# A change to a kernel

A Trainium2 kernel in Tile. Each change is traced through the code before it is run; then its result is given, and at the end why.

## The inputs

From the reference program:

~~~python
D_MODEL = 1024
BATCH = 1
SEQ = 256
DEPTH = 2
D_SSM = D_MODEL // 2
SSM_GROUP = 16
SSM_GROUPS = D_SSM // SSM_GROUP
SSM_STATE = 64
DT_MIN = 1e-3
DT_MAX = 1e-1
D_ATTN = D_MODEL - D_SSM
HEAD_DIM = 64
N_HEADS = D_ATTN // HEAD_DIM
MOBA_BLOCK = 256
MOBA_TOPK = 3
Q_CHUNK = 32
REL_BUCKETS = 32
REL_MAX_DIST = 128
CONV_WIDTH = 31
D_CONV = D_MODEL
FFN_HIDDEN = 2816
FFN_CONV_WIDTH = 3
N_EVEN = (DEPTH + 1) // 2
N_ODD = DEPTH // 2
EPS = 1e-6
_first_inputs = first_inputs
_narrow_inputs = first_inputs
GRID_W = 64
CTX_LEN = 256
N_MIXERS = 2
N_MLA = (DEPTH + 1) // 2
N_HYENA = DEPTH // 2
MLA_HEADS = 16
QK_NOPE = 64
QK_ROPE = 32
QK_DIM = QK_NOPE + QK_ROPE
V_HEAD = 64
Q_LORA = 512
KV_LORA = 256
ROPE_THETA = 10000.0
Q_BLOCK = 128
HY_BANDS = 16
HY_POS_DIM = 1 + 2 * HY_BANDS
HY_FILTER_HIDDEN = 64
HY_DECAY_SLOW = math.log(100.0) / 1.5
HY_DECAY_FAST = math.log(100.0) / 0.3
HY_FILTER_INIT = 0.02
D_FF = 2816
F32 = jnp.float32
_drawn_inputs = setup_inputs
def setup_inputs(seed=0):
    out = dict(first_inputs(seed))
    for name, value in second_inputs(seed + 1).items():
        if name != "x":
            out[name + "_2"] = value
    return out
def setup_inputs(seed=0):
    import zlib
    import numpy as np
    out = dict(_drawn_inputs(seed))
    spreads = {}
    factors = {'ctx_2': 8.0,
     'c_ctx_2': 8.0,
     'mod_b_2': 8.0,
     'norm_mix_g_2': 8.0,
     'norm_ffn_g_2': 22.964,
     'mla_w_dq_2': 8.0,
     'mla_g_q_2': 8.0,
     'mla_w_uq_2': 8.0,
     'mla_w_dkv_2': 6.514,
     'mla_g_kv_2': 8.0,
     'mla_w_uk_2': 8.0,
     'mla_w_uv_2': 6.418,
     'mla_w_o_2': 6.906,
     'hy_b_in_2': 8.0,
     'hy_conv_b_2': 8.0,
     'hy_f_b1_2': 4.041,
     'hy_f_freq1_2': 8.0,
     'hy_f_b2_2': 3.249,
     'hy_f_freq2_2': 8.0,
     'hy_decay_2': 4.539,
     'hy_b_out_2': 64.0,
     'ffn_conv_b_2': 61.019}
    for name, (base, spread) in spreads.items():
        noise = np.random.default_rng([zlib.crc32(name.encode()), seed]).standard_normal(out[name].shape)
        drawn = base * np.exp(spread * noise) if base else spread * noise
        out[name] = jnp.asarray(drawn.astype(out[name].dtype))
    for name, factor in factors.items():
        out[name] = (out[name] * factor).astype(out[name].dtype)
    return out
~~~

## The kernel

This version passes the check below. Parts that the changes do not touch are left out, as marked.

~~~python
import itertools
import math
from contextlib import ExitStack, contextmanager, nullcontext
from functools import partial
import numpy as np
import concourse.bass as bass
import concourse.tile as tile
from concourse import mybir
F32 = mybir.dt.float32
F32R = mybir.dt.float32r
I32 = mybir.dt.int32
AF = mybir.ActivationFunctionType
# ... lines 13 to 15 left out
P = 128
# ... lines 17 to 22 left out
TWO_PI = 2.0 * math.pi
# ... lines 24 to 38 left out
def constants():
# ... lines 40 to 46 left out
    ang = 2 * np.pi * (((2 * f[:, None] + 1) * t[None, :]) % 1024) / 1024
    c["hy_fre"], c["hy_fim"] = kt(np.cos(ang)), kt(np.sin(ang))
    ang = 2 * np.pi * (((2 * f[:, None] + 1) * (2 * t[None, :128] + 1)) % 2048) / 2048
# ... lines 50 to 54 left out
    ang = 2 * np.pi * (((2 * f[:, None] + 1) * (2 * t[None, :] + 1)) % 1024) / 1024
    cosm, sinm = np.cos(ang), np.sin(ang)
    f, n = np.arange(32), np.arange(32)
    ang = 2 * np.pi * (((2 * f[:, None] + 1) * (2 * n[None, :] + 1)) % 256) / 256
# ... lines 59 to 65 left out
    for n in (256, 64):
        ang = 2 * np.pi * (((2 * np.arange(n // 2)[:, None] + 1) * tau[None, :]) % (2 * n)) / (2 * n)
# ... lines 68 to 72 left out
    wpos = (2.0 * math.pi * np.arange(T, dtype=f32) / T).astype(f32)
# ... lines 74 to 86 left out
    cs, sn = np.cos(an).astype(np.float64).T, np.sin(an).astype(np.float64).T
# ... lines 88 to 121 left out
def pack(inp):
# ... lines 123 to 140 left out
    for nm in ("ssm_a_re", "ssm_a_im"):
        add(nm, i[nm][0].reshape(16, 2, 64).transpose(1, 2, 0).reshape(P, 16))
    ld = np.broadcast_to(i["ssm_log_dt"][0].reshape(16, 2, 1), (16, 2, 64))
    add("ssm_log_dt", ld.transpose(1, 2, 0).reshape(P, 16))
    for nm in ("ssm_b_re", "ssm_b_im"):
        add(nm, i[nm][0].reshape(16, 2, 64, 16).transpose(1, 2, 0, 3).reshape(P, 256))
    for nm in ("ssm_c_re", "ssm_c_im"):
        add(nm, i[nm][0].reshape(16, 2, 16, 64).transpose(1, 3, 0, 2).reshape(P, 256))
# ... lines 149 to 160 left out
    for nm in ("cm_b_in", "cm_dw_b", "cm_ln_g", "cm_ln_b", "cm_b_out"):
        add(nm, col(i[nm][0]))
# ... lines 163 to 181 left out
    for j, nm in enumerate(("hy_f_b1_2", "hy_f_freq1_2", "hy_f_b2_2", "hy_f_freq2_2")):
        h64[:64, j] = h64[64:, j] = i[nm][0]
# ... lines 184 to 236 left out
class Front:
    late, blocks = 5, 12
    def __init__(self, net, x, layer, gain, sh):
        self.net, self.x, self.layer, self.gain, self.sh = net, x, layer, gain, sh
        self.n, self.rest, self.held, self.r = 0, [], [], None
    def chunk(self, k):
# ... lines 243 to 246 left out
        if k == self.late:
# ... lines 248 to 251 left out
            s2 = self.sh[:, :, None].to_broadcast([P, DC, 2])
            net.split(self.zh[:, :, T:], self.zl[:, :, T:], s2)
        for k in ks:
            x, zh, zl = self.x[:, k, :], self.zh[:, k, :T], self.zl[:, k, :T]
            nc.scalar.activation(zh, x, AF.Copy, scale=self.g[:, k : k + 1])
            nc.vector.scalar_tensor_tensor(zl, x, self.g[:, k : k + 1], zh.bitcast(F32), op0=ALU.mult, op1=ALU.subtract)
# ... lines 258 to 269 left out
    def block(self, ps, wh, wl, evac):
# ... lines 271 to 274 left out
        if self.n == 0 or self.n == self.spread:
            with net.tc.issue_after(net.last.ins):
                r = next(self.stats)
# ... lines 278 to 285 left out
        for ps, evac in self.held:
# ... lines 287 to 292 left out
        self.held = []
        ks, self.rest = self.rest[:1], self.rest[1:]
        if ks:
            net.scaled(self.x, ks, self.r, self.g, self.sh, self.hi, self.lo)
class Net:
# ... lines 298 to 309 left out
        self.per = e(tc.tile_pool(name="per", bufs=1, reuse_waits="tile"))
        self.raw = e(tc.tile_pool(name="raw", bufs=5, reuse_waits="tile"))
        self.raws = [(self.raw, "raw")]
        self.mraw = e(tc.tile_pool(name="mraw", bufs=3, reuse_waits="tile"))
        self.hip = e(tc.tile_pool(name="hip", bufs=3, reuse_waits="tile"))
        self.lop = e(tc.tile_pool(name="lop", bufs=3, reuse_waits="tile"))
        self.tmp = e(tc.tile_pool(name="tmp", bufs=3, reuse_waits="tile"))
        self.ps = e(tc.tile_pool(name="ps", bufs=1, reuse_waits="tile", space=bass.MemoryType.PSUM))
        self.dram = e(tc.tile_pool(name="dram", bufs=1, reuse_waits="tile", space=bass.MemoryType.DRAM))
    def parall(self, name):
        t, w = next((t, w) for t, w in zip((self.p0, self.p1, self.p2), self.where) if name in w)
# ... lines 321 to 324 left out
    def banks(self, **rings):
        with self.tc.tile_pool(name="bk", bufs=1, reuse_waits="tile", space=bass.MemoryType.PSUM) as p:
            self.bk = p, rings
            yield
# ... lines 329 to 335 left out
        return self.ps.tile([P, 512], F32, name="sx", tag="sx", bufs=1)
    def t(self, shape, ring, bufs=None, dt=F32, pool=None):
        bufs = bufs or {"e": 4, "n": 5}.get(ring, 3)
# ... lines 339 to 342 left out
    def split(self, hi, lo, src):
        nc = self.nc
        nc.scalar.activation(hi, src, AF.Copy)
        return nc.vector.tensor_tensor(lo, src, hi.bitcast(F32), op=ALU.subtract)
# ... lines 347 to 349 left out
            return self.raw.tile([P, 1024], F32, name="raw")
# ... lines 351 to 353 left out
    def wsplit(self, src):
        nc = self.nc
        _, k, m = src.shape
        raw = self.room()
        nc.sync.dma_start(raw[:, : k * m].rearrange("p (k m) -> p k m", m=m), src)
        hi = self.hip.tile([P, 1024], F32R, name="hi")
# ... lines 360 to 406 left out
    def reduce_arg(self, out, x, shape, name, pool):
# ... lines 408 to 410 left out
        nc.vector.tensor_scalar(k, k, MAGIC, None, op0=ALU.subtract)
# ... lines 412 to 414 left out
        nc.vector.tensor_scalar(out, out, math.pi, -math.pi, op0=ALU.min, op1=ALU.max)
    def row(self, j):
        c = self.per.tile([P, D], F32, name="crow")
        self.nc.sync.dma_start(c, self.d["c_rows"][j : j + 1, :].to_broadcast([P, D]))
        self.nc.scalar.activation(c, c, AF.Silu)
        return c
    def dotted_with(self, layer, a, b, row, out):
        nc = self.nc
        for u in range(a, b):
            w = self.mraw.tile([P, D], F32, name="mraw")
# ... lines 425 to 429 left out
            yield
    def vectors(self, names):
        cs = self.per.tile([P, DC, 43], F32, name="cs")
        self.nc.vector.memset(cs, 0.0)
        for j, nm in enumerate(names):
            self.nc.scalar.activation(cs[:, :, 11 + 12 * j], self.parall(nm), AF.Silu)
        return cs
    def modulation(self, layer, blocks, cs, outs):
# ... lines 438 to 443 left out
        def product(g, wt, src, last=False):
            nc.tensor.matmul(acc[g * 32 : g * 32 + 32, :], wt, src, start=(g not in begun), stop=last)
            begun.add(g)
        n = 0
        for b in blocks:
            for k0 in range(0, 8, 2):
# ... lines 450 to 457 left out
                if k0 % 4 and n < 8 * len(blocks):
                    yield
# ... lines 460 to 466 left out
        for j, out in enumerate(outs):
# ... lines 468 to 472 left out
        yield
# ... lines 474 to 479 left out
    def dot(self):
        if next(self.dots[0][1], self) is self:
# ... lines 482 to 484 left out
    def step(self):
        if next(self.pending[0][1], self) is self:
# ... lines 487 to 500 left out
    def fill(self, n, after=None):
# ... lines 502 to 509 left out
    def behind(self, steps):
        with self.tc.issue_after(self.last.ins):
            return next(steps, steps) is not steps
# ... lines 513 to 517 left out
    def sums(self, st, c0, sq):
        for t in range(2):
            for i, q in enumerate(sq):
# ... lines 521 to 523 left out
    def rsqrt(self, v, n=2):
        nc = self.nc
        y, u = (self.t([P, n], nm + (str(n) if n > 2 else "")) for nm in ("ny", "nu"))
# ... lines 527 to 533 left out
    def spread(self, r, y):
        for t in range(2):
            self.nc.tensor.matmul(r[:, t * P : (t + 1) * P], y[:, t : t + 1].to_broadcast([P, P]), self.ident,
                                  start=True, stop=True)
    def stats(self, sq, dim):
# ... lines 539 to 543 left out
        yield last
        r = self.sx()
        self.spread(r, y)
        yield r[:, :T]
    def rstd(self, sq, dim, before=0, behind=0):
        steps = self.stats(sq, dim)
        self.fill(before, self.last)
        self.fill(behind, next(steps))
        return next(steps)
    def stats2(self, sq, sq2, r1):
# ... lines 554 to 563 left out
        yield None
# ... lines 565 to 568 left out
        yield r[:, :T]
    def sumsq(self, sq, src, k, n, scale=1.0, pool=None):
# ... lines 571 to 573 left out
        nc.scalar.activation(s, src, AF.Square, scale=scale)
# ... lines 575 to 580 left out
    def scaled(self, x, n, r, g, sh, hi, lo):
        nc = self.nc
        for k in range(n) if isinstance(n, int) else n:
            t = self.t([P, T], "n")
            nc.vector.scalar_tensor_tensor(t, x[:, k, :], g[:, k : k + 1], r, op0=ALU.mult, op1=ALU.mult)
            if sh is None:
                last = self.split(hi[:, k, :], lo[:, k, :], t)
            else:
                nc.scalar.activation(hi[:, k, :], t, AF.Identity, bias=sh[:, k : k + 1])
                last = nc.vector.scalar_tensor_tensor(lo[:, k, :], t, sh[:, k : k + 1], hi[:, k, :].bitcast(F32),
                                                      op0=ALU.add, op1=ALU.subtract)
        return last
    def operand(self):
        return (self.per.tile([P, DC, T], F32R, name="hh"), self.per.tile([P, DC, T], F32R, name="hl"))
    def norm(self, x, sq, g, sh, fill, r=None):
        if r is None:
            r = self.rstd(sq, D, *fill)
        hi, lo = self.operand()
        self.scaled(x, DC, r, g, sh, hi, lo)
# ... lines 600 to 618 left out
    def taps(self, z, w, j, b, src, offs):
        nc = self.nc
        nc.scalar.activation(z, src, AF.Identity, bias=b[:, j : j + 1], scale=w[0][:, j : j + 1])
        for k, o in enumerate(offs[1:], 1):
            a, s = (slice(-o, T), slice(0, T + o)) if o < 0 else (slice(0, T - o), slice(o, T))
            nc.vector.scalar_tensor_tensor(z[:, a], src[:, s], w[k][:, j : j + 1], z[:, a], op0=ALU.mult, op1=ALU.add)
    @contextmanager
    def more(self, bufs):
        with self.tc.tile_pool(name="raw2", bufs=bufs, reuse_waits="tile") as p:
            self.raws.append((p, "raw2"))
            self.hold = 5
            yield
            self.raws.pop()
    def down(self, w, hi, lo, evac, every=1.0, then=None, acc=None):
# ... lines 633 to 638 left out
        self.linear(w, range(Front.late, DC), hi, lo, evac, acc=acc)
    def ffn1(self, l, x, hi, lo, g2, sq, sq2=None, pool=None, mid=None, front=None, at={}, then=None):
        nc, d = self.nc, self.d
        with self.tc.tile_pool(name=f"ffn{l}", bufs=1, reuse_waits="tile") as fp:
# ... lines 643 to 663 left out
    def ffn2(self, l, x, hi, lo, g2, sq, mid, front=None):
        nc, d = self.nc, self.d
        with self.tc.tile_pool(name=f"ffn{l + 2}", bufs=1, reuse_waits="tile") as fp:
# ... lines 667 to 686 left out
    def softmax_t(self, s, nk, pth, ptl, qt, pool):
# ... lines 688 to 690 left out
        p = s if pool is None else self.t([P, nk], f"sp{nk}", 2, pool=pool)
# ... lines 692 to 697 left out
        for k in range(nk // P):
            nc.tensor.transpose(tr[:, k * P : (k + 1) * P], p[:, k * P : (k + 1) * P], self.ident)
        v = tr[:, :nk].rearrange("p (k q) -> p k q", q=P)
        self.split(pth[:, : nk // P, qt * P : (qt + 1) * P], ptl[:, : nk // P, qt * P : (qt + 1) * P], v)
    def ssm_params(self, sp, spt):
        nc, d, dram = self.nc, self.d, self.dram
        G = 16
        v = nc.vector
        S = [P, G]
        def small(name):
            return spt.tile(S, F32, name=name)
        are, aim = self.parall("ssm_a_re"), self.parall("ssm_a_im")
# ... lines 710 to 712 left out
        v.tensor_tensor(lr, are, dt, op=ALU.mult)
# ... lines 714 to 716 left out
        sn, cs, ab = small("s_sn"), small("s_cs"), small("s_ab")
        nc.scalar.activation(sn, th, AF.Sin)
        v.scalar_tensor_tensor(ab, th, -1.0, th, op0=ALU.mult, op1=ALU.max)
        v.tensor_scalar(ab, ab, -1.0, math.pi / 2, op0=ALU.mult, op1=ALU.add)
        nc.scalar.activation(cs, ab, AF.Sin)
        pr = sp.tile([P, 14, G], F32, name="pr")
        pi = sp.tile([P, 14, G], F32, name="pi")
        v.memset(pr[:, 0, :], 1.0)
        v.memset(pi[:, 0, :], 0.0)
        v.tensor_tensor(pr[:, 1, :], mag, cs, op=ALU.mult)
        v.tensor_tensor(pi[:, 1, :], mag, sn, op=ALU.mult)
        def cmul(o, n, a, b):
            t1 = self.t([P, 4, G], "s_t1", 1, pool=spt)[:, :n, :]
            br_, bi_ = (q[:, b : b + 1, :].to_broadcast([P, n, G]) for q in (pr, pi))
            ar_, ai_ = pr[:, a : a + n, :], pi[:, a : a + n, :]
            v.tensor_tensor(pr[:, o : o + n, :], ar_, br_, op=ALU.mult)
            v.tensor_tensor(t1, ai_, bi_, op=ALU.mult)
            v.tensor_tensor(pr[:, o : o + n, :], pr[:, o : o + n, :], t1, op=ALU.subtract)
            v.tensor_tensor(pi[:, o : o + n, :], ar_, bi_, op=ALU.mult)
            v.tensor_tensor(t1, ai_, br_, op=ALU.mult)
            v.tensor_tensor(pi[:, o : o + n, :], pi[:, o : o + n, :], t1, op=ALU.add)
# ... lines 738 to 745 left out
        v.tensor_scalar(nr, pr[:, 1, :], 1.0, None, op0=ALU.subtract)
        v.tensor_tensor(den, are, are, op=ALU.mult)
# ... lines 748 to 750 left out
        v.tensor_tensor(cr, nr, are, op=ALU.mult)
        v.tensor_tensor(t, pi[:, 1, :], aim, op=ALU.mult)
        v.tensor_tensor(cr, cr, t, op=ALU.add)
        v.tensor_tensor(cr, cr, den, op=ALU.mult)
        v.tensor_tensor(ci, pi[:, 1, :], are, op=ALU.mult)
        v.tensor_tensor(t, nr, aim, op=ALU.mult)
        v.tensor_tensor(ci, ci, t, op=ALU.subtract)
# ... lines 758 to 760 left out
        bbr = spt.tile([P, G, 32], F32, name="bbr")
        bbi = spt.tile([P, G, 32], F32, name="bbi")
        nc.gpsimd.memset(bbr, 0.0)
        nc.gpsimd.memset(bbi, 0.0)
        bc = lambda a: a[:, :, None].to_broadcast([P, G, 16])
        t2 = self.t([P, G, 16], "s_t2", 1, pool=spt)
        v.tensor_tensor(bbr[:, :, :16], bc(cr), bre, op=ALU.mult)
        v.tensor_tensor(t2, bc(ci), bim, op=ALU.mult)
        v.tensor_tensor(bbr[:, :, :16], bbr[:, :, :16], t2, op=ALU.subtract)
        v.tensor_tensor(bbi[:, :, :16], bc(cr), bim, op=ALU.mult)
        v.tensor_tensor(t2, bc(ci), bre, op=ALU.mult)
        v.tensor_tensor(bbi[:, :, :16], bbi[:, :, :16], t2, op=ALU.add)
        prr = spt.tile([P, 8, G], F32, name="prr")
        pir = spt.tile([P, 8, G], F32, name="pir")
        for k in range(8):
            nc.scalar.activation(prr[:, k, :], pr[:, 7 - k, :], AF.Copy)
            nc.scalar.activation(pir[:, k, :], pi[:, 7 - k, :], AF.Copy)
        qr = sp.tile([P, G, 9, 16], F32, name="qr")
        qi = sp.tile([P, G, 9, 16], F32, name="qi")
        def outer(o1, o2, n, pr, pi, yr, yi, sign, g0):
            gs = slice(g0, g0 + 4)
            sh = [P, 4, n, 16]
            pw = lambda q: q[:, 0:n, gs].rearrange("p n g -> p g n")[:, :, :, None].to_broadcast(sh)
            vv = lambda q: q[:, gs, None, :16].to_broadcast(sh)
            x = self.t([P, 4, 9, 16], "stt", 1, pool=spt)[:, :, :n, :]
            v.tensor_tensor(o1, pw(pr), vv(yr), op=ALU.mult)
            v.tensor_tensor(x, pw(pi), vv(yi), op=ALU.mult)
            v.tensor_tensor(o1, o1, x, op=ALU.subtract)
            v.tensor_tensor(o2, pw(pr), vv(yi), op=ALU.mult)
            v.tensor_tensor(x, pw(pi), vv(yr), op=ALU.mult)
            if sign > 0:
                v.tensor_tensor(o2, o2, x, op=ALU.add)
            else:
                v.scalar_tensor_tensor(o2, o2, -1.0, x, op0=ALU.mult, op1=ALU.subtract)
        tt_ = sp.tile([P, G, 2, 2, 64], F32, name="tt_")
        for g0 in range(0, G, 4):
            yield
            t1 = [self.t([P, 4, 8, 16], f"st1{n}", 2, pool=spt) for n in range(2)]
            outer(t1[0], t1[1], 8, prr, pir, bbr, bbi, 1, g0)
            for n in range(2):
                tr = self.ring("s")
                for g in range(4):
                    nc.tensor.transpose(tr[:, g * P : (g + 1) * P], t1[n][:, g].rearrange("p r h -> p (r h)"), self.ident)
                nc.scalar.activation(tt_[:, g0 : g0 + 4, :, n, :], tr.rearrange("p (g a m) -> p g a m", g=4, a=2), AF.Copy)
        for g0 in range(0, G, 4):
            yield
            outer(qr[:, g0 : g0 + 4], qi[:, g0 : g0 + 4], 9, pr, pi, cre, cim, -1, g0)
        yield
        kt = spt.tile([P, 8, P], F32, name="ktab")
        for par in range(2):
            ps = self.ring("s")
            r = slice(par * 64, par * 64 + 64)
            for s in range(4):
                for q in range(4):
                    gp = 4 * s + q
                    o = ps[q * 32 : q * 32 + 32, s * P : (s + 1) * P]
                    for n, (bb, qq) in enumerate(((bbr, qr), (bbi, qi))):
                        nc.tensor.matmul(o, bb[r, gp, :], qq[r, gp, 0:8, :].rearrange("p r h -> p (r h)"),
                                         start=(n == 0), stop=(n == 1), tile_position=(par * 64, q * 32))
            nc.scalar.activation(kt[:, 4 * par : 4 * par + 4, :].rearrange("p s m -> p (s m)"), ps, AF.Copy)
        dk = spt.tile([P, 8, 16], F32, name="dk")
        i16 = spt.tile([P, 16], F32, name="i16")
        nc.sync.dma_start(i16, d["k_i16"])
        v.tensor_tensor(dk, i16[:, None, :].to_broadcast([P, 8, 16]),
                        self.parall("ssm_dk")[:, :, None].to_broadcast([P, 8, 16]), op=ALU.mult)
        v.tensor_tensor(kt[:, :, 0:16], kt[:, :, 0:16], dk, op=ALU.add)
        kd = dram.tile([8, 4, 16, P], F32, name="kd")
        for q in range(4):
            nc.gpsimd.dma_start(kd[:, q, :, :].rearrange("s h m -> h s m"), kt[q * 32 : q * 32 + 16, :, :])
        kmat = sp.tile([P, 32, P], F32, name="kmat")
        nc.gpsimd.memset(kmat, 0.0)
        for j in range(8):
            nc.gpsimd.dma_start(kmat[j * 16 : j * 16 + 16, :, j * 16 :],
                              kd.rearrange("s q h m -> h (s q) m")[:, :, : (8 - j) * 16])
        self.ssm_t = dict(pr=pr, pi=pi, qr=qr, qi=qi, tt=tt_, kmat=kmat)
        yield
    def ssm_blocks(self, sp, ut):
        nc, v = self.nc, self.nc.vector
        us = sp.tile([P, 8, 8, 16], F32, name="us")
        for j0 in range(0, 8, 4):
            ps = self.ax()
            for j in range(4):
                for q in range(4):
                    nc.tensor.matmul(ps[q * 32 : q * 32 + 32, j * P : (j + 1) * P], ut[:, q, j0 + j :: 8], self.ident,
                                     start=True, stop=True)
            nc.scalar.activation(us[:, :, j0 : j0 + 4, :].rearrange("p s j h -> p j s h"),
                                 ps.rearrange("p (j s h) -> p j s h", j=4, s=8), AF.Copy)
        u2 = sp.tile([P, 8, 4, 32], F32, name="u2")
        for s0 in range(0, 8, 4):
            ps = self.ax()
            for s in range(4):
# ... lines 852 to 858 stand in the diff
        G = 16
        ug = lambda g: u2[:, g % 8, g // 8, :]
        wt = sp.tile([P, 2, 4, P], F32, name="wt", tag="ut")
        for par in range(2):
            ps = self.sx()
            for s in range(4):
                for q in range(4):
                    gp = 4 * s + q
                    nc.tensor.matmul(ps[q * 32 : q * 32 + 32, s * P : (s + 1) * P], ug(2 * gp + par),
                                     t["tt"][:, gp, par].rearrange("p n m -> p (n m)"), start=True, stop=True)
            nc.scalar.activation(wt[:, par].rearrange("p s m -> p (s m)"), ps, AF.Copy)
        X = sp.tile([P, 2, G, 33], F32, name="X")
        v.memset(X[:, :, :, 0:1], 0.0)
        for n in range(2):
            ps = self.sx()
            for par in range(2):
                for s in range(4):
# ... lines 876 to 894 stand in the diff
            s = 1 << k
# ... lines 896 to 901 stand in the diff
        t, X = self.ssm_t, self.ssm_x
        ug = lambda g: u2[:, g % 8, g // 8, :]
        ys = sp.tile([P, 8, 8, 16], F32, name="ys", tag="us")
        for par in range(2):
            ps = self.sx()
            r = slice(par * 64, par * 64 + 64)
            for s in range(4):
                for n in range(3):
                    for q in range(4):
                        gp = 4 * q + s
                        o = ps[q * 32 : q * 32 + 32, s * P : (s + 1) * P]
                        if n == 0:
                            nc.tensor.matmul(o, ug(2 * gp + par), t["kmat"][:, 16 * par + gp, :], start=True, stop=False)
                        else:
                            w = t["qr"] if n == 1 else t["qi"]
                            nc.tensor.matmul(o, X[r, n - 1, gp, 0:32], w[r, gp, 1:9, :].rearrange("p r h -> p (r h)"),
                                             start=False, stop=(n == 2), tile_position=(par * 64, q * 32))
            nc.scalar.activation(ys[:, :, par::2, :], ps.rearrange("p (s i h) -> p i s h", s=4, i=8), AF.Copy)
        y = sp.tile([P, 4, T], F32, name="y", tag="ut")
        yi = y.rearrange("p q (b i) -> p i q b", i=8)
        for i0 in range(0, 8, 4):
            tr = self.sx()
            for i in range(4):
                nc.tensor.transpose(tr[:, i * P : (i + 1) * P], ys[:, i0 + i].rearrange("p s h -> p (s h)"), self.ident)
            nc.scalar.activation(yi[:, i0 : i0 + 4], tr.rearrange("p (i q b) -> p i q b", i=4, q=4), AF.Copy)
        yc = sp.tile([P, 4, T], F32, name="yc", tag="u2")
        yhl = sp.tile([P, 2, 4, T], F32R, name="yhl", tag="kmat")
        yh, yl = yhl[:, 0], yhl[:, 1]
        for c in range(0, 4, 2):
            cc = slice(c, c + 2)
            q = yc[:, cc]
            nc.scalar.activation(q, y[:, cc], AF.Square)
            v.tensor_scalar(q, q, 0.044715, 1.0, op0=ALU.mult, op1=ALU.add)
            v.tensor_tensor(q, q, y[:, cc], op=ALU.mult)
            nc.scalar.activation(q, q, AF.Tanh, scale=math.sqrt(2.0 / math.pi))
            v.scalar_tensor_tensor(q, q, 1.0, y[:, cc], op0=ALU.add, op1=ALU.mult)
            self.split(yh[:, cc], yl[:, cc], q)
        return yc, yh, yl
    def layer_ab(self, x, hi, lo, g1, sq, sp, u2, vals, front):
        nc, d = self.nc, self.d
        v = nc.vector
        with self.tc.tile_pool(name="ab", bufs=1, reuse_waits="tile") as ap, self.banks(mm=2, s=2, ax=1, o=1):
            big = sp.tile([P, 12 * T], F32R, name="at", tag="tt_")
            at = big[:, : 8 * T].rearrange("p (i c t) -> p i c t", i=2, c=4)
            side = [big[:, o * T : o * T + T] for o in range(8, 12)]
            gb = ap.tile([P, 4], F32, name="gb")
            v.tensor_scalar(gb, self.parall("glu_b"), 0.5, None, op0=ALU.mult)
            def qk(c):
                o = [[side[2 * m + i] if c % 2 else self.t([P, T], f"qk{m}{i}", 1, F32R, ap) for i in range(2)] for m in range(2)]
                turned = lambda a: a.rearrange("p (t q) -> p t q", q=P)[:, :, ::-1]
                def evac(m, acc):
                    if m < 8:
                        self.split(*(turned(a) for a in o[0]), acc.rearrange("p (t q) -> p t q", q=P))
                    else:
# ... lines 956 to 965 stand in the diff
                    with self.tc.issue_after(self.last.ins):
                        yc, yh, yl = self.ssm_out(sp, ap, u2)
            ch, cl = self.operand()
            def evac_glu(m, acc):
                th = self.t([P, T], "e")
                nc.scalar.activation(th, acc, AF.Tanh, scale=0.25, bias=gb[:, m : m + 1])
                y = self.t([P, T], "e")
                v.scalar_tensor_tensor(y, th, 1.0, yc[:, m, :], op0=ALU.add, op1=ALU.mult)
                nc.scalar.activation(ch[:, m, :], y, AF.Copy, scale=0.25)
                v.scalar_tensor_tensor(cl[:, m, :], y, 0.25, ch[:, m, :].bitcast(F32), op0=ALU.mult, op1=ALU.subtract)
            self.linear(d["glu_w"], range(4), yh, yl, evac_glu)
            self.need(0)
            part = lambda a, i: lambda k: a[:, k, :] if k < 4 else at[:, i, k - 4, :]
            self.down(d["ab_out"], part(ch, 0), part(cl, 1), self.residual(x, g1, sq, front=front))
    def moba_heads(self, c, qk, vals, at, ap):
        nc = self.nc
        v = nc.vector
        tiles = ((0, P), (P, T))
        bias = [self.bias_rows(2 * c + e, ap) for e in range(2)]
        s = [self.ring("s") for _ in range(2)]
        for qt, (c0, nk) in enumerate(tiles):
            for i, (a, b) in enumerate(((0, 0), (1, 0), (0, 1))):
                for e in range(2):
                    r = slice(e * 64, e * 64 + 64)
                    nc.tensor.matmul(s[e][:, c0 : c0 + nk], qk[0][a][r, qt * P : qt * P + P], qk[1][b][r, :nk],
                                     start=(i == 0), stop=(i == 2))
        pt = []
        for e in range(2):
            sb = self.t([P, 384], "ssb", 3, pool=ap)
            m, sm, ri = (self.t([P, 2], n, 4) for n in ("smax2", "ssum2", "sinv2"))
            for qt, (c0, nk) in enumerate(tiles):
                v.scalar_tensor_tensor(sb[:, c0 : c0 + nk], s[e][:, c0 : c0 + nk], 0.125, bias[e][:, T - nk :],
                                       op0=ALU.mult, op1=ALU.add)
                v.tensor_reduce(m[:, qt : qt + 1], sb[:, c0 : c0 + nk], axis=AX.X, op=ALU.max, negate=True)
                nc.scalar.activation(sb[:, c0 : c0 + nk], sb[:, c0 : c0 + nk], AF.Exp, bias=m[:, qt : qt + 1],
                                     accum_out=sm[:, qt : qt + 1])
            v.reciprocal(ri, sm)
            for qt, (c0, nk) in enumerate(tiles):
                v.tensor_scalar(sb[:, c0 : c0 + nk], sb[:, c0 : c0 + nk], ri[:, qt : qt + 1], None, op0=ALU.mult)
            tr = self.ax()
            for k in range(3):
                nc.tensor.transpose(tr[:, k * P : (k + 1) * P], sb[:, k * P : (k + 1) * P], self.ident)
            p = self.t([P, 384], "pt", 2, pool=ap)
            nc.scalar.activation(p.rearrange("p (k q) -> p k q", q=P)[:, :, ::-1],
                                 tr[:, :384].rearrange("p (k q) -> p k q", q=P), AF.Copy)
            pt.append(p)
        o = self.ring("o")[:, :T]
        for kt, qs, ps in ((0, slice(0, T), slice(0, T)), (1, slice(P, T), slice(T, 384))):
            for e in range(2):
                nc.tensor.matmul(o[e * 64 : e * 64 + 64, qs], vals[:, kt, c * P + e * 64 : c * P + e * 64 + 64], pt[e][:, ps],
                                 start=(kt == 0), stop=(kt == 1))
        self.split(at[:, 0, c, :], at[:, 1, c, :], o)
    def bias_table(self, bp):
        nc, d = self.nc, self.d
        oh = bp.tile([33, 384], F32, name="oh")
        rb = bp.tile([33, 8], F32, name="rb")
        nc.sync.dma_start(oh, d["k_bucket"])
        nc.sync.dma_start(rb, d["relb"])
        ps = self.sx()
        nc.tensor.matmul(ps[:8, :384], rb, oh, start=True, stop=True)
        ln = bp.tile([8, 384], F32, name="ln")
        nc.scalar.activation(ln, ps[:8, :384], AF.Copy)
        self.bd = self.dram.tile([8, 384], F32, name="bd")
        nc.scalar.dma_start(self.bd, ln)
    def bias_rows(self, h, pool):
        t = self.t([P, T], "bias", 3, pool=pool)
        src = self.bd[h]
        ap = bass.AP(tensor=src.tensor, offset=src.offset, ap=[[1, P], [1, T]])
        self.nc.scalar.dma_start(t, ap)
        return t
    def turn_pairs(self, out, j, a, pool):
        nc, v = self.nc, self.nc.vector
        eo = self.t([P, T], "eo", 2, pool=pool)
        v.tensor_tensor(eo[:, :P], a[:, :P], a[:, : P - 1 : -1], op=ALU.add)
        v.tensor_tensor(eo[:, P:], a[:, :P], a[:, : P - 1 : -1], op=ALU.subtract)
        tr = self.ax()
        for t in range(2):
            nc.tensor.transpose(tr[:, t * P : (t + 1) * P], eo[:, t * P : (t + 1) * P], self.ident)
        nc.scalar.activation(out[:, :, j * P : (j + 1) * P], tr[:, :T].rearrange("p (t c) -> p t c", c=P), AF.Copy)
    def cm_filter(self, cp):
# ... lines 1046 to 1056 left out
        yield
# ... lines 1058 to 1064 left out
        yield cf, cg, H
    def layer_cm(self, x, hi, lo, g1, sq, cmf, front):
        nc, d = self.nc, self.d
        v = nc.vector
        with self.tc.tile_pool(name="cm", bufs=1, reuse_waits="tile") as cp:
            cf, cg, H = cmf
            db, db2, bm = (cp.tile([P, n], F32, name=nm) for nm, n in (("cmdb", 8), ("cmdb2", 8), ("cmbm", 1)))
# ... lines 1072 to 1074 left out
            v.tensor_scalar(db, self.parall("cm_dw_b"), bm, None, op0=ALU.subtract)
# ... lines 1076 to 1079 left out
            at = [cp.tile([P, 2, b - a], F32, name=f"cmat{n}") for n, (a, b) in enumerate(cols)]
            au = [cp.tile([P, b - a], F32, name=f"cmau{n}") for n, (a, b) in enumerate(cols)]
            for a in au:
                nc.gpsimd.memset(a, 0.0)
            def pair(j):
# ... lines 1085 to 1087 left out
                def val(m, acc):
# ... lines 1089 to 1095 left out
                    v.tensor_tensor(au[n][:32, cc], at[n][:32, 0, cc], at[n][:32, 1, cc], op=ALU.subtract)
# ... lines 1097 to 1104 left out
            def part(n, a, b):
                s = slice(a, b)
                vr, vi = (self.mm()[:, : b - a] for _ in range(2))
                for i, q in enumerate((vr, vi)):
                    nc.tensor.matmul(q, cf[:, i, :], at[n][:, 1 - i, :], start=True, stop=True)
                for i, p, q, sign in ((0, vr, vi, -1.0), (1, vi, vr, 1.0)):
                    t1 = self.t([P, 512], "dt", 3, pool=cp)[:, : b - a]
                    v.tensor_tensor(Y[:, i, s], H[:, 0, s], p, op=ALU.mult)
                    v.tensor_tensor(t1, H[:, 1, s], q, op=ALU.mult)
                    v.scalar_tensor_tensor(Y[:, i, s], t1, sign, Y[:, i, s], op0=ALU.mult, op1=ALU.add,
                                           accum_out=su[:, i, n : n + 1])
                yield
# ... lines 1117 to 1120 left out
                yield
            parts = [part(n, a, b) for n, (a, b) in enumerate(cols)]
# ... lines 1123 to 1139 left out
            for j in range(8):
# ... lines 1141 to 1149 left out
                v.scalar_tensor_tensor(z[:, j, : P - 1 : -1], ps[:, P:T], db2[:, j : j + 1], od, op0=ALU.add, op1=ALU.subtract)
# ... lines 1151 to 1160 left out
    def kv_latent(self, hi, lo, ckh, ckl, pe, half, kv, pool=None, acc=None):
# ... lines 1162 to 1171 left out
        yield
        stats = self.stats(sq, 256)
        next(stats)
        yield
        self.scaled(kv, 2, next(stats), self.parall("g_kv"), None, ckh[:, :, s], ckl[:, :, s])
        yield
    def ctx_operand(self, cxp, ch, cl, modc):
# ... lines 1179 to 1181 left out
        sh = modc[:, 0:8]
# ... lines 1183 to 1187 left out
        yield
# ... lines 1189 to 1193 left out
        yield
        with self.tc.issue_after(self.last.ins):
            r = next(stats)
        for k in range(DC):
            t = self.t([P, T], "n2", pool=cxp)
            nc.vector.scalar_tensor_tensor(t, cx[k], g[:, k : k + 1], r, op0=ALU.mult, op1=ALU.mult)
            nc.scalar.activation(ch[:, k, :], t, AF.Identity, bias=sh[:, k : k + 1])
            nc.vector.scalar_tensor_tensor(cl[:, k, :], t, sh[:, k : k + 1], ch[:, k, :].bitcast(F32),
                                           op0=ALU.add, op1=ALU.subtract)
        yield
    def layer_mla(self, x, hi, lo, g1, sq, ckh, ckl, pe, final, front):
        nc, d = self.nc, self.d
        v = nc.vector
        with self.tc.tile_pool(name="mla", bufs=1, reuse_waits="tile") as mp:
            turn = itertools.cycle(("mm", "s"))
            both = lambda: self.ring(next(turn))
# ... lines 1210 to 1216 left out
            next(latent)
# ... lines 1218 to 1241 left out
            with self.tc.issue_after(self.last.ins):
                r = next(qst)
# ... lines 1244 to 1265 left out
            def scores(j, qq):
                out = []
                for i in range(2):
                    k = (2 * j + i) % 4
                    for qt in range(2):
# ... lines 1271 to 1275 left out
                        p = self.t([P, 512], "sp", 4, pool=mp)
# ... lines 1277 to 1326 left out
    def hy_filters(self, fp, hp, H):
# ... lines 1328 to 1350 left out
        nc.sync.dma_start(dec, d["hy_decay"].to_broadcast([P, D]))
        v.scalar_tensor_tensor(dec, dec, -1.0, dec, op0=ALU.mult, op1=ALU.max)
        fre, fim = (hp.tile([P, 2, T], F32, name=nm) for nm in ("fre", "fim"))
        nc.sync.dma_start(fre, d["k_hy_fre"])
        nc.sync.dma_start(fim, d["k_hy_fim"])
        yield
        cur, w = z, w1
        for n in range(2):
# ... lines 1359 to 1366 left out
            yield
        net = b
        for t in range(2):
            win = fp.tile([P, D], F32, name="win")
            nc.scalar.activation(win, dec, AF.Exp, scale=tt[:, t : t + 1])
            for n in range(2):
                s = slice(n * 512, n * 512 + 512)
                pf, pb = self.ax(), self.ax()
                for i, q in enumerate((pf, pb)):
# ... lines 1376 to 1382 left out
                v.tensor_tensor(hd[:, t, s], f, b, op=ALU.subtract)
                if t == 0:
                    v.tensor_tensor(hs[:1, 0, s], hs[:1, 0, s], skip[:, s], op=ALU.add)
                yield
        for n in range(2):
            s = slice(n * 512, n * 512 + 512)
            for i, (m, m0, src) in enumerate(((fre, 0, hs), (fre, P, hs), (fim, 0, hd), (fim, P, hd))):
                ps = self.ax()
                for k in range(2):
                    nc.tensor.matmul(ps, m[:, k, m0 : m0 + P], src[:, k, s], start=(k == 0), stop=(k == 1))
                nc.scalar.activation(H[:, i, s], ps, AF.Copy)
                yield
    def layer_hy(self, x, hi, lo, g1, sq, hyp, H, front):
        nc, d = self.nc, self.d
        v = nc.vector
        with self.tc.tile_pool(name="hy", bufs=1, reuse_waits="tile") as hp:
# ... lines 1399 to 1408 left out
            def conv(dst, j, acc):
                z = self.t([P, T], "e")
                nc.scalar.activation(z, acc, AF.Identity, bias=self.par("hy_b_in", j))
                self.taps(dst, w, j, cb, z, (0, -1, 1))
# ... lines 1413 to 1428 left out
            hx = hyf.enter_context(self.tc.tile_pool(name="hx", bufs=1, reuse_waits="tile"))
            x1 = hx.tile([P, 8, T], F32, name="x1")
            Y = hyp.tile([P, 4, D], F32, name="Y", tag="hsd")
            def part(n, f):
# ... lines 1433 to 1437 left out
                for q, a, b, op in ((f, pa, pb, ALU.add), (2 + f, pb, pa, ALU.subtract)):
                    t1 = self.t([P, 512], "dt", 3, pool=hx)
                    v.tensor_tensor(Y[:, q, s], hr, a, op=ALU.mult)
                    v.tensor_tensor(t1, hi_, b, op=ALU.mult)
                    v.tensor_tensor(Y[:, q, s], Y[:, q, s], t1, op=op)
# ... lines 1443 to 1448 left out
            for j in range(8):
# ... lines 1450 to 1458 left out
                v.tensor_tensor(y[:, : P - 1 : -1], pa, od, op=ALU.subtract)
# ... lines 1460 to 1464 left out
    def run(self, out):
        nc, d, per = self.nc, self.d, self.per
# ... lines 1467 to 1472 left out
        cs = self.vectors(("c",))
# ... lines 1474 to 1479 left out
        with self.tc.tile_pool(name="sp", bufs=1, reuse_waits="tile") as sp:
            ut = sp.tile([P, 4, T], F32, name="ut")
            with self.tc.tile_pool(name="spt", bufs=1, reuse_waits="tile") as spt, self.banks(mm=4, ax=1, s=1):
# ... lines 1483 to 1491 left out
                params = self.ssm_params(sp, spt)
                next(params)
                with self.tc.issue_after(self.chain.ins):
                    next(params)
                hi, lo = self.operand()
                g = per.tile([P, DC], F32, name="a00")
                with self.tc.manual_schedule(engines={nc.sync.engine}):
                    for half in range(2):
# ... lines 1500 to 1513 left out
                        with self.tc.issue_after(last.ins):
                            for _ in range((2, 1)[half]):
                                next(params)
                for m in range(4):
                    nc.scalar.activation(ut[:, m, :], acc[m][:, :T], AF.Copy)
                u2 = self.ssm_blocks(sp, ut)
                self.bias_table(spt)
                vals = sp.tile([P, 2, 512], F32, name="vals")
# ... lines 1522 to 1539 left out
            self.layer_ab(x, hi, lo, six(0, 2), sq, sp, u2, vals, f)
# ... lines 1541 to 1553 left out
        def mid():
            self.need(2)
            with self.tc.issue_after(self.last.ins):
                cmf.extend(next(cm))
        self.ffn1(0, x, f, None, six(0, 5), sq, mid=mid, front=f2, at={8: lambda: next(cm)})
# ... lines 1559 to 1573 left out
        with self.tc.tile_pool(name="lat", bufs=1, reuse_waits="tile") as lat:
# ... lines 1575 to 1582 left out
            with self.tc.tile_pool(name="cx", bufs=1, reuse_waits="tile") as cxp:
# ... lines 1584 to 1586 left out
                def context():
# ... lines 1588 to 1591 left out
                    next(latent)
# ... lines 1593 to 1598 left out
                with self.more(4):
                    self.ffn1(1, x, f, None, six(1, 5), sq, sq2, lat, context, f2, {j: lambda: next(ctx) for j in (15, 17, 18)}, latent)
# ... lines 1601 to 1623 left out
        with self.tc.tile_pool(name="hyH", bufs=1, reuse_waits="tile") as hyp:
# ... lines 1625 to 1642 left out
        for k in range(0, DC, 2):
            c = o[:, k : k + 2, :]
            v.tensor_tensor(c, c, r[:, None, :].to_broadcast([P, 2, T]), op=ALU.mult)
# ... lines 1646 to 1661 left out
~~~

## The check

Each version is built for the chip and then run in the instruction-level simulator with its race detector on. The run must end, and the outputs must be finite and agree with the reference within bounds. A version can fail by a data race, a semaphore race, a deadlock, NaN or inf, wrong values, a read of memory that it has not written, or a refusal by the build. The simulator fills memory that was never written with NaN and refuses most reads of bytes that still belong to an earlier tile. Tile gives a tile its slot at its first write; tiles of one tag take their slots in the order in which the code first writes them, while other ready work may be reordered; a deadlock over slots is found when the kernel is built. The race detector takes semaphore waits and drains, with what follows from them, as order. Queue order serves between TensorE's matmuls and transposes, except in the row-tile case below; on another engine it does not order a compute instruction's write after an earlier compute instruction's read, whatever the distance. It also counts as data races, when nothing orders them, two engines on one PSUM bank and 32-partition quadrant, reads included; two matmuls from different row tiles of one tiling mode into one bank and quadrant; and two Pool instructions in which different Q7 cores both read or both write the same 16 partitions, the cores being counted from each operand's start partition. A wait on an engine's compute instruction covers its earlier compute instructions. Most reads of SBUF or PSUM bytes last written under another tensor's name are refused, padding included.

## Change 1, to the kernel above

~~~diff
--- before.py
+++ after.py
@@ -852,7 +852,7 @@
                 nc.tensor.transpose(ps[:, s * P : (s + 1) * P], us[:, s0 + s].rearrange("p j h -> p (j h)"), self.ident)
             nc.scalar.activation(u2[:, s0 : s0 + 4].rearrange("p s q b -> p (s q b)"), ps, AF.Copy)
         return u2
-    def ssm(self, sp, u2):
+    def ssm(self, sp, ap, u2):
         nc, d, dram = self.nc, self.d, self.dram
         v = nc.vector
         t = self.ssm_t
@@ -876,19 +876,21 @@
                     nc.tensor.matmul(ps[par * 64 : par * 64 + 64, s * P : (s + 1) * P],
                                      wt[:, par, s, n * 64 : n * 64 + 64], self.ident, start=True, stop=True)
             nc.scalar.activation(X[:, n, :, 1:], ps.rearrange("p (g b) -> p g b", b=32), AF.Copy)
-        tx = sp.tile([P, 2, 2, G, 8, 3], F32, name="tx", tag="tt_")
+        tx = [sp.tile([P, 1024], F32, name=f"tx{n}", tag=t) for n, t in enumerate(("us", "ut"))]
+        tx = [[a[:, i * 384 : i * 384 + 384].rearrange("p (g m k) -> p g m k", g=G, k=3) for i in range(2)] for a in tx]
         X4 = X[:, :, :, 1:].rearrange("p n g (m i) -> p n g m i", i=4)
         def step(dst, src, k0, nk):
             _, _, _, nm, _ = dst.shape
             sh = [P, G, nm, nk]
             pw = lambda q: q[:, k0 : k0 + nk, :].rearrange("p k g -> p g k")[:, :, None, :]
-            t1, t2 = tx[:, 0, :, :, :nm, :nk], tx[:, 1, :, :, :nm, :nk]
-            for n in range(2):
-                v.tensor_tensor(t1[:, n], src[:, n].to_broadcast(sh), pw(t["pr"]).to_broadcast(sh), op=ALU.mult)
-                v.tensor_tensor(t2[:, n], src[:, 1 - n].to_broadcast(sh), pw(t["pi"]).to_broadcast(sh), op=ALU.mult)
-            for n in range(2):
-                v.tensor_tensor(dst[:, n], dst[:, n], t1[:, n], op=ALU.add)
-                v.tensor_tensor(dst[:, n], dst[:, n], t2[:, n], op=ALU.subtract if n == 0 else ALU.add)
+            for n, e in enumerate((v, nc.gpsimd)):
+                t1, t2 = (a[:, :, :nm, :nk] for a in tx[n])
+                e.tensor_tensor(t1, src[:, n].to_broadcast(sh), pw(t["pr"]).to_broadcast(sh), op=ALU.mult)
+                e.tensor_tensor(t2, src[:, 1 - n].to_broadcast(sh), pw(t["pi"]).to_broadcast(sh), op=ALU.mult)
+                e.tensor_tensor(t1, t1, t2, op=ALU.subtract if n == 0 else ALU.add)
+            for n, e in enumerate((v, nc.gpsimd)):
+                e.tensor_tensor(dst[:, n], dst[:, n], tx[n][0][:, :, :nm, :nk], op=ALU.add)
+        yield
         for i in range(1, 4):
             step(X4[:, :, :, :, i : i + 1], X4[:, :, :, :, i - 1 : i], 8, 1)
         for k in range(3):
@@ -896,6 +898,7 @@
             step(X4[:, :, :, s:, 3:4], X4[:, :, :, : 8 - s, 3:4], 11 + k, 1)
         step(X4[:, :, :, 1:, 0:3], X4[:, :, :, :7, 3:4], 8, 3)
         self.ssm_x = X
+        yield
     def ssm_out(self, sp, ap, u2):
         nc, dram = self.nc, self.dram
         v = nc.vector
@@ -956,10 +959,13 @@
                         self.split(*o[1], acc)
                 self.linear(d["ab_in"], [4 + c, 8 + c], hi, lo, evac)
                 return o
-            self.ssm(sp, u2)
+            states = self.ssm(sp, ap, u2)
+            next(states)
             cur = qk(0)
             for c in range(4):
                 nxt = qk(c + 1) if c < 3 else None
+                if c == 0:
+                    next(states)
                 self.moba_heads(c, cur, vals, at, ap)
                 cur = nxt
                 if c == 1:
~~~

### Trace

1. Hunks in order.
 - `ssm` gains `ap`, which is a parameter only.
 - `tx` was one `[P, 2, 2, G, 8, 3]` tile on tag `tt_`. It becomes two `[P, 1024]` tiles of `sp` on tags `us` and `ut`, each viewed as two `[P, 16, 8, 3]` pieces.
 - `step` splits component n=0 to Vector and n=1 to GpSimd. It combines t1 and t2 first, then adds into `dst`.
 - A `yield` comes before the recurrences and another after `self.ssm_x = X`.
 - `layer_ab` runs the first part before `qk(0)` and the second after `qk(1)`, at c == 0.

2. Python names. `for n, t in enumerate(("us", "ut"))` sits in a list comprehension. Does it replace `t = self.ssm_t`, which `pw(t["pr"])` needs? A comprehension has its own scope, so `t` stays the dictionary. `G = 16` is set above. The generator `(a[:, :, :nm, :nk] for a in tx[n])` is unpacked on the same line, with the current n. Closed.

3. Shapes. Each piece is `i * 384 : i * 384 + 384`: columns 0..383 and 384..767, inside 1024. With g=16 and k=3, m = 384 / 48 = 8. The calls need (nm, nk) = (8,1) three times, then (7,1), (6,1), (4,1), then (7,3). All fit in 8 by 3, and the two pieces are disjoint. `dst.shape` still has five entries, so nm is the fourth. Powers read are index 8, then 11, 12, 13, then 8..10, within 14 rows of `pr` and `pi`.

4. Space. Tag `us` held `us` and `ys`, 8*8*16 = 1024 floats; tag `ut` held `ut`, `wt` and `y`, 1024 floats each. Both new tiles are 1024 floats, so neither tag grows. Tag `tt_` stays at 16*2*2*64 = 4096 floats through `tt_` itself. No growth.

5. Slots on `us`. First writes in code order are `us` (ssm_blocks), `tx0` (second part), `ys` (ssm_out, c == 1). The last printed readers of `us` are the transposes into `ps` that build `u2`, earlier in the code. The last reader of `tx0` is the Vector add of the last step, before `ys` is written. No later part reads `us`. Closed.

6. Slots on `ut`. First writes in order are `ut`, `wt`, `tx1`, `y`. `wt` is read by `wt[:, par, s, n * 64 : n * 64 + 64]`, the X matmuls of the first part. `tx1` is obtained by `sp.tile` before the yield but first written after it, and the slot follows the first write. Could `tx1` wait on something that waits on it? Its release condition is those X matmuls, which need `wt` and a `sx` bank evacuated by ScalarE. Neither depends on the recurrences. No cycle.

7. Slots on `tt_`. `big` is written first by `side` in `qk(1)`, which now comes before the recurrences. Would the old `tx` have broken there? It is gone from this tag. `tt_` itself is read only by `t["tt"][:, gp, par]` in the first part, which `next(states)` issues ahead of `qk(0)`. So the order is `tt_`, then `big`, and `big` waits for finished PE reads only. The recurrences read `t["pr"]` and `t["pi"]`, separate tiles of `sp` that share no printed tag. Closed.

8. Arithmetic. For n=0: t1 = re(src)*pr, t2 = im(src)*pi, t1 − t2, added to re(dst). For n=1: im*pr + re*pi, added to im(dst). The old code added t1 and then applied t2 with the same signs; only rounding differs.

9. Overlap of src and dst. First trip: i = 1, src column 0, dst column 1, disjoint. Middle trip, k=0: s=1, dst m = 1..7 and src m = 0..6 at i=3, so m = 1..6 overlap. Does either add reach dst before the other engine has read src? All six multiply and combine instructions are written before both adds. GpSimd's t2 reads `src[:, 0]`, which Vector's add rewrites; Vector's t2 reads `src[:, 1]`, which GpSimd's add rewrites. The framework records both write-after-read pairs and supplies semaphores. Last trip: src is i=3 with m 0..6, dst is i=0..2 with m 1..7, disjoint.

10. Between steps. Step 2 on Vector reads `src[:, 1]` written by GpSimd's add, and GpSimd reads `src[:, 0]` written by Vector: tracked read-after-write pairs. Scratch `tx[0]` is touched by Vector alone and `tx[1]` by GpSimd alone. A later step's multiply rewrites t1 after the add has read it on the same engine; that pair is also in the access history and no critical section hides it. X's initial contents come from the Vector memset of column 0 and the ScalarE copies of columns 1..32, so every element read is written under the name X.

11. GpSimd legality. Operands are `X4`, `pr`, `pi` and `tx1`, all fp32 in SBUF; none is in PSUM, which the Trainium skill's GPSIMD page says that engine cannot reach. Are there too many dimensions? After `src[:, n]` the pattern is partition plus g, m, k: three free dims, the same as Vector's. All start at partition 0 over 128 partitions, so core k handles 16k..16k+15 in every one. The skill's warning concerns a core reading what a different core wrote in the preceding Pool instruction; here partition-to-core assignment is constant. Earlier printed Pool memsets of `bbr`, `bbi` and `kmat` also start at 0.

12. Vector beside GpSimd. The skill's SBUF page says two-input Vector instructions block against Pool reads on the shared interface: a delay, not a race. Vector's two inputs all start in quadrant 0, so the quadrant hang condition is absent.

13. Scratch reads. t1 and t2 are written over exactly `[:nm, :nk]` and read over the same range in the same step. The unused columns 768..1023 and the unused m, k positions are never read.

14. Generator use. First `next(states)` runs to the yield with `wt` and X built; the second runs at c == 0 and sets `self.ssm_x`. `ssm_out` runs at `if c == 1`, one trip later, and reads `self.ssm_x`. The final `yield` avoids StopIteration. PSUM use of `self.sx()` all lies in the first part and keeps its place. `u2` is read by `ug` before `yc` takes its tag.

15. Queue cycles. GpSimd now holds the n=1 work after the `kmat` DMAs of `ssm_params`. Those depend on `kt` and `kd`, produced without the recurrences. Vector's adds wait for GpSimd's earlier reads, and GpSimd's adds for Vector's earlier reads; each wait points backward in code order, so no cycle forms.

16. Weighing. The riskiest access is the crossed write-after-read on X in the doubling steps, closed by both adds standing in a separate loop after all the reads. The next is the moved first write of `big` on `tt_`, closed by the first part's matmuls preceding it. No fault was found, and the forecast is that the version passes.

Verdict before the run: it passes the check (chance of passing: 93 in 100).

### Result

The version passed the check. It also gave the right result on a Trainium2 chip.

## Why change 1 passed

A near version deadlocked:

~~~text
DeadlockException: Deadlock detected!
Tile cs_5982 (needed by I-5983, InstMemset from kernel.py::433) is waiting for a slot of tag 'cs' (without tag= or offset=, a tile's tag is its name) of pool 'per' (bufs=1); all of that tag's slots are held by cs_85.
Tile crow_7940 (needed by I-7941, InstDMACopy from kernel.py::418) is waiting for a slot of tag 'crow' (without tag= or offset=, a tile's tag is its name) of pool 'per' (bufs=1); all of that tag's slots are held by crow_879.
Tile tx_955 (needed by I-1121, InstTensorTensor from kernel.py::887) is waiting for a slot of tag 'tt_' of pool 'sp' (bufs=1); all of that tag's slots are held by at_893.
[cut]
~~~

From that version to this one:

~~~diff
--- before.py
+++ after.py
@@ -877,5 +877,6 @@
                                      wt[:, par, s, n * 64 : n * 64 + 64], self.ident, start=True, stop=True)
             nc.scalar.activation(X[:, n, :, 1:], ps.rearrange("p (g b) -> p g b", b=32), AF.Copy)
-        tx = sp.tile([P, 2, 2, G, 8, 3], F32, name="tx", tag="tt_")
+        tx = [sp.tile([P, 1024], F32, name=f"tx{n}", tag=t) for n, t in enumerate(("us", "ut"))]
+        tx = [[a[:, i * 384 : i * 384 + 384].rearrange("p (g m k) -> p g m k", g=G, k=3) for i in range(2)] for a in tx]
         X4 = X[:, :, :, 1:].rearrange("p n g (m i) -> p n g m i", i=4)
         def step(dst, src, k0, nk):
@@ -884,10 +885,10 @@
             pw = lambda q: q[:, k0 : k0 + nk, :].rearrange("p k g -> p g k")[:, :, None, :]
             for n, e in enumerate((v, nc.gpsimd)):
-                t1, t2 = (tx[:, n, i, :, :nm, :nk] for i in range(2))
+                t1, t2 = (a[:, :, :nm, :nk] for a in tx[n])
                 e.tensor_tensor(t1, src[:, n].to_broadcast(sh), pw(t["pr"]).to_broadcast(sh), op=ALU.mult)
                 e.tensor_tensor(t2, src[:, 1 - n].to_broadcast(sh), pw(t["pi"]).to_broadcast(sh), op=ALU.mult)
                 e.tensor_tensor(t1, t1, t2, op=ALU.subtract if n == 0 else ALU.add)
             for n, e in enumerate((v, nc.gpsimd)):
-                e.tensor_tensor(dst[:, n], dst[:, n], tx[:, n, 0, :, :nm, :nk], op=ALU.add)
+                e.tensor_tensor(dst[:, n], dst[:, n], tx[n][0][:, :, :nm, :nk], op=ALU.add)
         yield
         for i in range(1, 4):
~~~

The weakest place is the slot of the recurrence scratch, because the recurrences now run at the second `next(states)`, after `qk(1)`. In `qk`, odd `c` writes `side`, four slices of `big`, which sits on `tag="tt_"` with one slot. The near version kept `tx` on `tt_` too. Its first write came after that of `big`, and the message says `tx_955` waits while the slot is "held by at_893". The cycle then follows from the code: `big` is released only after `ab_out` reads `at`. That product also needs `ch` and `cl`, which come from `ssm_out`, which needs `self.ssm_x` from the recurrences that need `tx`. The `cs` and `crow` waits are likely downstream.

The line that prevents this is `tag=t) for n, t in enumerate(("us", "ut"))`. First writes run `us`, `tx0`, `ys` on one tag and `ut`, `wt`, `tx1`, `y` on the other. Every earlier tile there has its last reader in `ssm_blocks` or before the first `yield`, and `ys` and `y` are written only in `ssm_out`. The deciding rule, that a slot is given at the first write and in code order, is the check's, and the message shows it at work. Before the change `tx` shared `tt_` safely, since all of `ssm` ran ahead of `qk(0)`.

The trace in hindsight. Steps 5, 6 and 7 decided it: they order the first writes on `us`, `ut` and `tt_`, and step 7 places the first write of `big` in `qk(1)`, ahead of the recurrences. Step 7 asked whether `tx` on `tt_` would have broken and answered only that it is gone; it did not follow the cycle through `self.ssm_x` and `ab_out`. The near version's message shows the wait of `tx` on the slot that `at` holds; the rest of the cycle is read from the code. Step 3 rests partly on left-out lines, since rows 2 to 13 of `pr` and `pi` are filled there. The pass, on the simulator and on a chip, settles the crossed reads and adds on X in steps 9 and 10 and the GpSimd operands in step 11.

To carry over. When part of a routine is moved behind other work, list each one-slot tag's tiles by first write, and check that no tile first written in the moved part shares a tag with one written earlier whose release needs that part's result.
